# A change to a kernel

A Trainium2 kernel in raw Bass. Each change is traced through the code before it is run; then its result is given, and at the end why.

## The inputs

From the reference program:

~~~python
D_MODEL = 1024
BATCH = 1
SEQ = 512
DEPTH = 2
CHUNK = 64
QBLOCK = 128
EPS = 1e-6
ADA_STD = 0.2
D_FF = 4 * D_MODEL
MIX_A = D_MODEL // 2
POOL_WINDOWS = (2, 4, 8, 16)
POOL_GROUPS = len(POOL_WINDOWS)
POOL_CH = MIX_A // POOL_GROUPS
MIX_B = D_MODEL - MIX_A
SSM_GROUP = 16
SSM_GROUPS = MIX_B // SSM_GROUP
SSM_STATE = 64
DT_MIN = 1e-3
DT_MAX = 1e-1
HEAD_DIM = 64
C_HEADS = (D_MODEL // 2) // HEAD_DIM
D_HEADS = (D_MODEL // 2) // HEAD_DIM
C_W = C_HEADS * HEAD_DIM
D_W = D_HEADS * HEAD_DIM
IDX_HEADS = 8
IDX_DIM = 64
IDX_SCALE = (IDX_HEADS ** -0.5) * (IDX_DIM ** -0.5)
TOPK_MAX = 256
IN_CD_WIDTHS = (C_W, C_W, C_W, IDX_HEADS * IDX_DIM, IDX_DIM, IDX_HEADS, D_W, D_W, D_W)
IN_CD = sum(IN_CD_WIDTHS)
N_EVEN = (DEPTH + 1) // 2
N_ODD = DEPTH // 2
kernel_name = "hybrid_pool_s5_dsa_stickbreak_trunk"
_drawn_inputs = setup_inputs
def setup_inputs(seed: int = 0) -> dict:
    key = jax.random.key(seed)
    ks = jax.random.split(key, 26)
    f32 = jnp.float32
    nrm = lambda k, shape, s: jax.random.normal(k, shape, f32) * s
    D = D_MODEL
    G, P, C = SSM_GROUPS, SSM_STATE, SSM_GROUP
    return {
        "x": nrm(ks[0], (BATCH, SEQ, D), 1.0),
        "c": nrm(ks[1], (BATCH, D), 1.0),
        "norm_g": 1.0 + nrm(ks[2], (DEPTH, 2, D), 0.1),
        "ada_w": nrm(ks[3], (DEPTH, 2, D, 3 * D), ADA_STD * D ** -0.5),
        "ada_b": nrm(ks[4], (DEPTH, 2, 3 * D), 0.01),
        "mlp_w1": nrm(ks[5], (DEPTH, D, D_FF), D ** -0.5),
        "mlp_w2": nrm(ks[6], (DEPTH, D_FF, D), D_FF ** -0.5),
        "ab_w_in": nrm(ks[7], (N_EVEN, D, MIX_A + MIX_B), D ** -0.5),
        "ab_w_out": nrm(ks[8], (N_EVEN, MIX_A + MIX_B, D), (MIX_A + MIX_B) ** -0.5),
        "pool_w": nrm(ks[9], (N_EVEN, POOL_GROUPS, POOL_CH, POOL_CH), POOL_CH ** -0.5),
        "pool_scale": 1.0 + nrm(ks[10], (N_EVEN, MIX_A), 0.1),
        "ssm_lam_re": -0.5 + nrm(ks[11], (N_EVEN, G, P), 0.01),
        "ssm_lam_im": jnp.pi * jnp.arange(P, dtype=f32) + nrm(ks[12], (N_EVEN, G, P), 0.01),
        "ssm_log_dt": jax.random.uniform(ks[13], (N_EVEN, G), f32, math.log(DT_MIN), math.log(DT_MAX)),
        "ssm_b_re": nrm(ks[14], (N_EVEN, G, P, C), (2 * C) ** -0.5),
        "ssm_b_im": nrm(ks[15], (N_EVEN, G, P, C), (2 * C) ** -0.5),
        "ssm_c_re": nrm(ks[16], (N_EVEN, G, C, P), (2 * P) ** -0.5),
        "ssm_c_im": nrm(ks[17], (N_EVEN, G, C, P), (2 * P) ** -0.5),
        "ssm_d": nrm(ks[18], (N_EVEN, MIX_B), 1.0),
        "glu_w": nrm(ks[19], (N_EVEN, MIX_B, MIX_B), MIX_B ** -0.5),
        "glu_b": nrm(ks[20], (N_EVEN, MIX_B), 0.01),
        "cd_w_in": nrm(ks[21], (N_ODD, D, IN_CD), D ** -0.5),
        "cd_w_out": nrm(ks[22], (N_ODD, C_W + D_W, D), (C_W + D_W) ** -0.5),
        "final_g": 1.0 + nrm(ks[23], (D,), 0.1),
    }
def setup_inputs(seed=0):
    import zlib
    import numpy as np
    out = dict(_drawn_inputs(seed))
    spreads = {}
    factors = {'ssm_lam_re': 64.0,
     'ssm_b_re': 3.076,
     'ssm_b_im': 3.373,
     'ssm_c_re': 3.248,
     'ssm_c_im': 3.056,
     'glu_b': 25.979}
    for name, (base, spread) in spreads.items():
        noise = np.random.default_rng([zlib.crc32(name.encode()), seed]).standard_normal(out[name].shape)
        drawn = base * np.exp(spread * noise) if base else spread * noise
        out[name] = __import__('jax').numpy.asarray(drawn.astype(out[name].dtype))
    for name, factor in factors.items():
        out[name] = (out[name] * factor).astype(out[name].dtype)
    return out
~~~

## The kernel

This version passes the check below. Parts that the changes do not touch are left out, as marked.

~~~python
import math
import concourse.bass as bass
from concourse import mybir
ALU = mybir.AluOpType
ACT = mybir.ActivationFunctionType
F32 = mybir.dt.float32
F32R = mybir.dt.float32r
I32 = mybir.dt.int32
AX_X = mybir.AxisListType.X
P = 128
D = 1024
L = 512
KC = D // P
NB = L // P
FF = 4 * D
SQ = KC - 1
SLOT = 256
QUARTERS = 4
QT = FF // QUARTERS // P
EPS = 1e-6
CHUNK = 64
HALF = D // 2
G, S, C = 32, 64, 16
RUN = P // C
NRUN = L // RUN
GT = G // 2
WINDOWS = (2, 4, 8, 16)
PAD = 16
BAND = P + PAD
H, HD = 8, 64
TOPK = 128
IDX_SCALE = (8 ** -0.5) * (64 ** -0.5)
SLOPES = [2.0 ** (-8.0 * (h + 1) / H) for h in range(H)]
UNSEEN = -1.0e30
TAKEN = -3.0e38
FAR = 1.0e30
ADA_Q = 3 * D // 4
ADA_RING = 3
ADA_FIRST = 8
def trunk(nc, x, c, norm_g, ada_w, ada_b, mlp_w1, mlp_w2, ab_w_in, ab_w_out, pool_w, pool_scale,
# ... lines 41 to 43 left out
    def place(name, shape, dt=F32, offset=None):
        size = 4 * math.prod(shape[1:])
        if offset is None:
            offset = cursor[0]
            cursor[0] += (size + 31) // 32 * 32
        return nc.alloc_sbuf_tensor_at(name, shape, dt, offset=offset)
# ... lines 50 to 80 left out
    def lay(at, name, shape, dt=F32):
        t = place(name, shape, dt, offset=at[0])
        at[0] += (4 * math.prod(shape[1:]) + 31) // 32 * 32
        return t
# ... lines 85 to 127 left out
    ua = lay(at, "ua", [P, 4, L])
    v_tok = place("v_tok", [P, NB, HALF], F32, offset=f_at)
    g_tmp = place("g_tmp", [P, GT // 2, RUN + 1, C], F32, offset=at[0])
    ada_acc_b = place("ada_acc_b", [P, ADA_Q], F32, offset=at[0])
# ... lines 132 to 135 left out
    def band(g):
        return work[g // 2][:, g % 2 * (BAND + PAD):g % 2 * (BAND + PAD) + BAND]
    def first_band(g):
        return work[g // 2][:, g % 2 * (BAND + PAD) + BAND:(g % 2 + 1) * (BAND + PAD)]
# ... lines 140 to 157 left out
    def decay(half):
        return work[2 + half][:, 0:GT // 2 * NRUN]
# ... lines 160 to 188 left out
    def probs(step, i):
        if step % 2:
            return probs_b[:, p_at[i]:p_at[i] + (i + 1) * P]
        return work[i][:, 0:(i + 1) * P]
    def score_bank(step, n):
        return bank[(6 if step == 0 else 2) + n % 2]
# ... lines 195 to 198 left out
    psum = nc.alloc_psum_tensor("psum", [P, 8 * L], F32)
    bank = [psum[:, i * L:(i + 1) * L] for i in range(8)]
    u_dram = nc.dram_tensor("u_scratch", (HALF, L), F32, kind="Internal").ap()
    y_dram = nc.dram_tensor("y_scratch", (HALF, L), F32, kind="Internal").ap()
    def sem(name):
        return nc.alloc_semaphore(name)
    def cols(w, c0, n=SLOT):
        return w.rearrange("(k p) n -> p k n", p=P)[:, :, c0:c0 + n]
    slots = []
    AB_IN = len(slots)
    slots += [cols(ab_w_in[0], c0) for c0 in (HALF, HALF + SLOT, 0, SLOT)]
    GLU = len(slots)
    slots += [glu_w[0].rearrange("(k p) n -> p k n", p=P)]
    AB_OUT = len(slots)
    slots += [cols(ab_w_out[0], c0) for c0 in range(0, D, SLOT)]
    MLP = [len(slots)]
    slots += [None] * (8 * QUARTERS)
    CD_IN = len(slots)
    CD = dict(qc=0, kc=512, vc=1024, qi=1536, ki=2048, wi=2112, qd=2120, kd=2632, vd=3144)
# ... lines 218 to 220 left out
        for half in range(1 if name == "ki" else 2):
            cd_slots.append((name, half))
            slots.append(None if name == "ki" else cols(cd_w_in[0], CD[name] + half * SLOT))
    KI = CD_IN + cd_slots.index(("ki", 0))
    CD_OUT = len(slots)
# ... lines 226 to 228 left out
    NSLOT = len(slots)
    INDEX = [(i, h) for i in range(1, NB) for h in range(8)]
    INDEX_GROUP = 4
    index_first = CD_IN + cd_slots.index(("qd", 0))
    def index_group(n, r):
        at_ = 2 * (n - index_first) + r
        if at_ < 0:
            return range(0)
        return range(min(at_ * INDEX_GROUP, len(INDEX)), min((at_ + 1) * INDEX_GROUP, len(INDEX)))
# ... lines 238 to 275 left out
    ada_used = sem("ada_used")
    ada_used_pe = sem("ada_used_pe")
    ada_sum = sem("ada_sum")
    mods_part = sem("mods_part")
    mods_ready = sem("mods_ready")
    small_in = sem("small_in")
# ... lines 282 to 317 left out
    bands = sem("bands")
    v_ps = sem("v_ps")
    v_copied = sem("v_copied")
    c_wide_zero = sem("c_wide_zero")
    c_wide_ready = sem("c_wide_ready")
# ... lines 323 to 378 left out
    def w1_src(layer, q, i):
        return mlp_w1[layer].rearrange("(k p) n -> p k n", p=P)[
            :, :, bass.ds(q * (FF // QUARTERS) + i * SLOT, SLOT)]
    def w2_src(layer, q, i):
        v = mlp_w2[layer].rearrange("(k p) n -> p k n", p=P)
        return v[:, bass.ds(q * QT, QT), i * SLOT:(i + 1) * SLOT]
    ADA_STEPS = 8 * 4
    ADA_EARLY = 8 * 2
    ADA_UNITS = {2: (0, 2 * D, HALF), 3: (0, 2 * D + HALF, HALF)}
    for u in range(4):
        ADA_UNITS[4 + u] = (1, u * ADA_Q, ADA_Q)
    def ada_src(a, qt, k):
        return ada_w[a // 2, a % 2, k * P:(k + 1) * P, bass.ds(qt * ADA_Q, ADA_Q)]
    def y_rows(half, i):
        return y_dram.rearrange("(g c) t -> c g t", c=C)[
            :, half * GT:(half + 1) * GT, i * NRUN:(i + 1) * NRUN]
# ... lines 395 to 398 left out
        def rows(v):
            return v.rearrange("(r c) -> r c", c=P)
# ... lines 401 to 405 left out
        def load(n, src, q=None):
            if n >= 2:
                sp.wait_ge(lo_ready, n - 1 + (0 if q is None else 8 * q))
            dst = raw[n % 2][:, :, :]
            if n == GLU:
                dst = dst.rearrange("p a b -> p (a b)").rearrange("p (k n) -> p k n", k=4)
            sp.dma_start(dst, src).then_inc(raw_in[n % 2], 16)
        def load_first(e):
            if e >= ADA_FIRST:
                sp.wait_ge(ada_used_pe, e - ADA_FIRST + 1)
            part = D if e < 8 else 0
            sp.dma_start(ada_first[:, e % ADA_FIRST, :], ada_w[0, 0, e % 8 * P:(e % 8 + 1) * P, part:part + D])\
              .then_inc(ada_in0[e % ADA_FIRST], 16)
        ada_next = [0]
        def more_ada(count):
            for _ in range(count):
                n = ada_next[0]
                a, c0, w = ADA_UNITS[2 + n // 8]
                if n >= ADA_RING:
                    sp.wait_ge(ada_used, n - ADA_RING + 1)
                sp.dma_start(ada_ring[:, n % ADA_RING, 0:w], ada_w[0, a, n % 8 * P:(n % 8 + 1) * P, c0:c0 + w])\
                  .then_inc(ada_in[n % ADA_RING], 16)
                ada_next[0] += 1
# ... lines 429 to 459 left out
        def quarter(layer, q):
            n0 = MLP[layer]
            for i in range(8):
                load(n0 + i, w1_src(layer, q, i) if i < 4 else w2_src(layer, q, i - 4), q)
                if layer == 0:
                    for e in (2 * i, 2 * i + 1):
                        sp.wait_ge(ada_used, 2 * ADA_STEPS - ADA_EARLY - 16 + e + 1 + 16 * q)
                        sp.dma_start(ada_l1_ring[:, e, :], ada_src(2 + e // 8, q, e % 8))\
                          .then_inc(ada_l1[i], 16)
# ... lines 469 to 479 left out
        for half in range(2):
# ... lines 481 to 487 left out
        def own(ins):
            pool_n[0] += 1
            ins.then_inc(pool_own, 1)
        def settle():
            pool.wait_ge(pool_own, pool_n[0])
# ... lines 493 to 528 left out
        def square_tile(k, wait):
            wait()
            if squares[0]:
                pool.wait_ge(sumsq_ready, squares[0])
            if k == 0:
                ins = pool.tensor_tensor(sumsq[:, :], xT[:, k, :], xT[:, k, :], ALU.mult)
            else:
                own(pool.tensor_tensor(work[3][:, 0:L], xT[:, k, :], xT[:, k, :], ALU.mult))
                settle()
                ins = pool.tensor_tensor(sumsq[:, :], sumsq[:, :], work[3][:, 0:L], ALU.add)
            ins.then_inc(sumsq_ready, 1)
            squares[0] += 1
        for half in range(2):
# ... lines 542 to 552 left out
        def mlp(layer):
            t0 = first_tile[MLP[layer] + 8 * (QUARTERS - 1) + 4]
            for k in range(SQ):
                square_tile(k, lambda: pool.wait_ge(dve_drain, drains[t0 + k][1]))
# ... lines 557 to 565 left out
        def keep_causal(buf, j, signal):
            v = buf[:, z_at[j]:z_at[j] + P]
            ins = pool.affine_select(out=v, in_=v, compare_op=ALU.is_gt, fill=0.0, base=0,
                                     pattern=[[1, P]], channel_multiplier=-1)
            ins.then_inc(signal, 1)
# ... lines 571 to 584 left out
    def _(act):
        def own(ins):
            act_n[0] += 1
            ins.then_inc(act_own, 1)
        def settle():
            act.wait_ge(act_own, act_n[0])
        def rows(v):
            return v.rearrange("(r c) -> r c", c=P)
# ... lines 593 to 600 left out
        def prep(n, q=None):
            m, over = n, 0
            if q is not None:
                over = q
            act.wait_ge(raw_in[n % 2], landed[n] + 64 * over)
            if n >= 2:
                act.wait_ge(tile_done, first_tile[n - 1] + 16 * over)
            w = HD + 8 if n == KI else SLOT
            act.activation(w_hi[n % 2][:, :, 0:w], raw[n % 2][:, :, 0:w], ACT.Copy).then_inc(hi_ready, 1)
        act.wait_ge(params, 1)
        act.activation(sm[:, 0, :], pb[:, 56:72], ACT.Exp).then_inc(setup_act, 1)
# ... lines 612 to 616 left out
        for k in range(KC):
            act.wait_ge(xT_ps, k + 1)
            act.activation(xT[:, k, :], bank[k % 4], ACT.Copy).then_inc(xT_out, 1)
        x_sums = small[:, 52:56]
        for b in range(NB):
# ... lines 622 to 631 left out
        def ada_rows_out(u):
            act.wait_ge(ada_used_pe, 8 * u + 8)
            own(act.activation(first_acc[u][:, 0:HALF], bank[4], ACT.Copy))
            act.activation(first_acc[u][:, HALF:], bank[5], ACT.Copy).then_inc(ada_row, 1)
            settle()
        def f_out(i):
            act.wait_ge(mats_ps, i + 1)
            dst = (e_re, e_im)[i // 4][:, (i % 4) * 4:(i % 4) * 4 + 4, :]
            act.activation(dst.rearrange("p t n -> p (t n)"), bank[2 + i % 2], ACT.Copy).then_inc(mats_out, 1)
        def token_rms(a, last_tile):
            act.preload_act_table(ACT.Sqrt)
            act.wait_ge(dve_drain, drains[last_tile][1])
            act.activation(work[2][:, 0:L], xT[:, KC - 1, :], ACT.Square).then_inc(last_square, 1)
            act.wait_ge(norm_sum, a)
            act.activation(rms_col, bank[5][:, 0:NB], ACT.Sqrt, scale=1.0 / D, bias=eps_t[:, 0:1])\
               .then_inc(norm_rms, 1)
        def modulate(a):
            act.wait_ge(mods_ready, a + 1)
            for k in range(KC):
                if a == 0 and k == 4:
                    prep(1)
                act.wait_ge(xn_ready, 8 * a + k + 1)
                act.activation(h_hi[:, k, :], work[k % 4][:, 0:L], ACT.Identity, bias=mods[:, a, k:k + 1])\
                   .then_inc(hh_ready, 1)
        ada_rows_out(0)
        f_out(0)
        f_out(1)
        act.wait_ge(params_ps, 2)
        for ri in range(2):
            for g2 in range(2):
                part = slice(S * g2, S * g2 + S)
                own(act.activation(cb[ri][part, :, :],
                                   bank[ri].rearrange("p (t g c) -> p g t c", g=2, c=C)[part, g2], ACT.Copy))
        settle()
        act.sem_inc(c_ready, 1)
        f_out(2)
        f_out(3)
        ada_rows_out(1)
        prep(0)
        f_out(4)
        f_out(5)
        modulate(0)
        f_out(6)
        f_out(7)
        def copy_tile(t, dst, src=None, **kw):
            act.wait_ge(tile_done, t + 1)
            act.activation(dst, bank[t % 4] if src is None else src, ACT.Copy, **kw).then_inc(act_drain, 1)
        def u_by_runs():
            act.wait_ge(u_out, 16 * 4)
            act.wait_ge(bd_ready, 1)
            act.wait_ge(turns, 1)
            for m in range(0, RUN, 2):
                j = RUN - 1 - m
                act.dma_start(u_run[m * C:(m + 1) * C, :, :],
                              u_dram.rearrange("(g c) t -> c g t", c=C)[:, :, j * NRUN:(j + 1) * NRUN])\
                   .then_inc(u_in, 16)
        for n in (AB_IN, AB_IN + 1):
            for r in range(2):
                t = first_tile[n] + r
                ct = 2 * (n - AB_IN) + r
                copy_tile(t, ub[:, ct, :, :], bank[t % 4].rearrange("p (k j) -> p j k", j=RUN))
                act.wait_ge(act_drain, drains[t][1])
                act.dma_start(u_dram[ct * P:(ct + 1) * P, :],
                              ub[:, ct, :, :].rearrange("p j k -> p (j k)")).then_inc(u_out, 16)
            prep(n + 2)
        u_by_runs()
        for half in range(2):
            mag = sm[:, 5, half * GT // 2:(half + 1) * GT // 2].unsqueeze(2)
            d_ = decay(half).rearrange("p (t k) -> p t k", k=NRUN)
            own(act.activation(d_, mag.to_broadcast([P, GT // 2, NRUN]), ACT.Copy))
            settle()
            act.activation(d_[:, :, 0:1], mag, ACT.Copy, scale=0.0).then_inc(decay_ready, 1)
        own(act.activation(rot_c[:, :, :], rot_s[:, :, :], ACT.Sin, scale=3.1415925))
        settle()
        own(act.activation(rot_c[:, :, :], rot_c[:, :, :], ACT.Square))
        own(act.activation(rot_s[:, :, :], rot_s[:, :, :], ACT.Sin, scale=6.283185))
        settle()
        act.sem_inc(rot_sin, 1)
        for r in range(2):
            copy_tile(first_tile[AB_IN + 2] + r, ua[:, r, :])
        prep(GLU)
        for i in range(8, 12):
            act.wait_ge(mats_ps, i + 1)
            t = (i - 8) * 4
            act.activation(kr[:, t:t + 4, :].rearrange("p t n -> p (t n)"), bank[i % 2][0:2 * C, :],
                           ACT.Copy).then_inc(mats_out, 1)
        act.wait_ge(mats_out, 12)
        act.wait_ge(toep_zero, 1)
        for m in range(0, RUN, 2):
            for g2 in range(2):
                act.dma_start(
                    toep[m * C:(m + 1) * C, :, :].rearrange("c (t g) n -> c g t n", g=2)[
                        :, g2, :, (RUN - 1 - m) * C:],
                    kr[g2 * C:(g2 + 1) * C, :, 0:(m + 1) * C]).then_inc(toep_in, 16)
        for r in range(2):
            copy_tile(first_tile[AB_IN + 3] + r, ua[:, 2 + r, :])
        prep(AB_OUT)
        act.preload_act_table(ACT.Gelu_apprx_tanh)
        for half in range(2):
            for b in (2 * half, 2 * half + 1):
                act.wait_ge(y_ps, b + 1)
                act.activation(y_run[:, half * GT + b % 2:(half + 1) * GT:2, :],
                               bank[b].rearrange("p (g k) -> p g k", k=NRUN), ACT.Gelu_apprx_tanh)\
                   .then_inc(y_copied, 1)
            act.wait_ge(y_copied, 2 * half + 2)
            for i in range(0, RUN, 2):
                act.dma_start(y_rows(half, i), y_run[i * C:(i + 1) * C, half * GT:(half + 1) * GT, :])\
                   .then_inc(y_out_s[half], 16)
        for b in range(NB):
            act.wait_ge(v_ps, NB)
            act.activation(v_tok[:, b, :], bank[4 + b], ACT.Copy).then_inc(v_copied, 1)
        act.wait_ge(states, 2)
        for ct in range(4):
            act.wait_ge(y_in[ct // 2], 16 * 2)
            act.activation(yg_hi[:, ct, :], y_t[:, ct, :], ACT.Copy).then_inc(gelu_hi, 1)
            if ct == 1:
                act.preload_act_table(ACT.Sigmoid)
                for g in range(4):
                    act.wait_ge(pool_ps, g + 1)
                    act.activation(h_hi[:, g, :], bank[4 + g], ACT.Identity, scale=pb[:, 16 + g:17 + g])\
                       .then_inc(cat_hi, 1)
        for m in range(4):
            t = first_tile[GLU] + m
            act.wait_ge(tile_done, t + 1)
            act.activation(gate_t[:, m, :], bank[t % 4], ACT.Sigmoid, bias=pb[:, 20 + m:21 + m])\
               .then_inc(act_drain, 1)
        for m in range(4):
            act.wait_ge(cat_mid, m + 1)
            act.activation(h_hi[:, 4 + m, :], cat_f[:, m, :], ACT.Copy).then_inc(cat_hi, 1)
        for n in range(AB_OUT, MLP[0]):
            prep(n + 1)
        token_rms(1, first_tile[MLP[0]] - 1)
        modulate(1)
        def quarter(layer, q, last=False):
            n0, t0 = MLP[layer], first_tile[MLP[layer]]
            a0 = 32 * layer
            for i in range(8):
                if not (last and i == 7):
                    prep(n0 + i + 1, q)
                if i < 4:
                    for r in range(2):
                        t = 2 * i + r
                        act.wait_ge(tile_done, t0 + t + 1 + 16 * q)
                        if t >= 2:
                            act.wait_ge(a_ready, a0 + t - 1 + 8 * q)
                        act.activation(work[t % 2][:, 0:L], bank[(t0 + t) % 4], ACT.Relu)\
                           .then_inc(act_drain, 1)
                        act.wait_ge(act_drain, drains[t0 + t][1] + 8 * q)
                        act.activation(a_hi[:, t, :], work[t % 2][:, 0:L], ACT.Square)\
                           .then_inc(square_done, 1)
        with act.Fori(0, QUARTERS) as q:
            quarter(0, q)
        token_rms(2, first_tile[CD_IN] - 1)
        modulate(2)
        def index_relu(group):
            for cnt in group:
                i, h = INDEX[cnt]
                act.wait_ge(idx_ps, cnt + 1)
                if cnt >= 2:
                    act.wait_ge(idx_acc, cnt - 1)
                act.activation(work[cnt % 2][:, 0:(i + 1) * P], bank[4 + cnt % 4][:, 0:(i + 1) * P],
                               ACT.Relu).then_inc(idx_rel, 1)
        def out_hi(pair):
            for tile, b, signal in ((pair, 7, oc_ps), (4 + pair, 6, o_ps)):
                act.wait_ge(signal, 2 * pair + 2)
                act.activation(h_hi[:, tile, :], bank[b], ACT.Copy).then_inc(cat_hi, 1)
        def z_copies(step, blocks):
            z = z_sb[step % 3]
            if step >= 3:
                act.wait_ge(o_ps, step - 2)
            for j in blocks:
                act.wait_ge(z_ps, NB * step + j + 1)
                act.activation(z[:, z_at[j]:z_at[j] + (NB - j) * P], score_bank(step, j)[:, 0:(NB - j) * P],
                               ACT.Copy).then_inc(z_copied, 1)
        def prob_exps(step, order):
            for n in order:
                i = NB - 1 - n
                act.wait_ge(max_ready, NB * step + n + 1)
                act.activation(probs(step, i), probs(step, i), ACT.Exp, bias=small[:, i:i + 1],
                               accum_out=small[:, 8 + i:9 + i]).then_inc(p_exp, 1)
        def soft_logs(step):
            s_ = sp_sb[step % 2]
            act.wait_ge(z_abs, step + 1)
            own(act.activation(s_[:, :], s_[:, :], ACT.Exp, scale=-1.0))
            settle()
            act.activation(s_[:, :], s_[:, :], ACT.Ln, bias=eps_t[:, 1:2]).then_inc(z_soft, 1)
        for j, (name, half) in enumerate(cd_slots):
            n = CD_IN + j
            prep(n + 1)
            t0 = first_tile[n]
            if n == CD_OUT - 1:
                act.preload_act_table_set("natural_log_exp_and_others")
            if name == "ki":
                copy_tile(t0, ki_t[0:HD, :], bank[t0 % 4][0:HD, :])
                own(act.activation(ki_t[HD:, :], bank[t0 % 4][0:HD, :], ACT.Copy))
                settle()
                copy_tile(t0 + 1, wi_row[HD:HD + 8, :], bank[t0 % 4][HD:HD + 8, :], scale=IDX_SCALE)
            elif name in ("vd", "vc"):
                for b in range(NB):
                    copy_tile(t0 + b, qk[name][:, b, half * SLOT:(half + 1) * SLOT],
                              bank[(t0 + b) % 4][:, 0:SLOT])
# ... lines 833 to 837 left out
            else:
                dst = qi_t if name == "qi" else qk[name]
                for r in range(2):
                    copy_tile(t0 + r, dst[:, 2 * half + r, :], scale=HD ** -0.5 if name in ("qd", "qc") else 1.0)
                    if n == index_first and r == 0:
                        act.wait_ge(wi_ps, 1)
                        act.activation(wi_t[:, :, :].rearrange("p b h -> p (b h)"), bank[7][:, 0:NB * 8],
                                       ACT.Copy).then_inc(wi_ready, 1)
                    index_relu(index_group(n, r))
        soft_logs(0)
        for step in range(1, H + 1):
            if step < H:
                z_copies(step, range(2 if step == 1 else NB))
            for n in range(NB):
# ... lines 852 to 855 left out
                act.activation(pT[:, 0:i + 1, i * P:(i + 1) * P],
                               bank[n % 2][:, 0:(i + 1) * P].rearrange("p (j q) -> p j q", q=P),
                               ACT.Copy).then_inc(t_copied, 1)
            if step == 1:
                z_copies(step, range(2, NB))
# ... lines 861 to 886 left out
        for half in range(2):
            for b in range(0, NB, 2):
                act.wait_ge(fin_ps, NB * half + b + 1)
                act.activation(y_out[:, b, half * HALF:(half + 1) * HALF], bank[NB * (1 - half) + b], ACT.Copy,
                               scale=out_rms[:, b:b + 1]).then_inc(fin_act, 1)
    @block.vector
    def _(dve):
        def own(ins):
            dve_n[0] += 1
            ins.then_inc(dve_own, 1)
        def settle():
            dve.wait_ge(dve_own, dve_n[0])
        def tt(o, a, b, op):
            own(dve.tensor_tensor(o, a, b, op))
            settle()
        def ts(o, a, s1, s2, op0, op1=ALU.bypass):
            own(dve.tensor_scalar(o, a, s1, s2, op0, op1))
            settle()
        def stt(o, a, s1, b, op0, op1):
            own(dve.scalar_tensor_tensor(out=o, in0=a, scalar=s1, in1=b, op0=op0, op1=op1))
            settle()
# ... lines 908 to 921 left out
        def ada_steps(count):
            for _ in range(count):
                ada_step()
# ... lines 925 to 944 left out
        DT, LRDT, TH, RED, MAG, MAG8, SIN, SINH, COS, AR, AI, DEN, RD, X1, X2, ZR, ZI, K_, CU, SU, \
            PH, RS = (0, 1, 2, 3, 4, 5, 6, 7, 8, 9, 10, 11, 12, 13, 14, 15, 16, 17, 18, 19, 20, 21)
        def v(i):
            return sm[:, i, :]
        lr, li = pb[:, 24:40], pb[:, 40:56]
        M, A, SB = ALU.mult, ALU.add, ALU.subtract
# ... lines 951 to 1006 left out
        def token_rstd(a):
            dve.wait_ge(norm_rms, a + 1)
            own(dve.reciprocal(rms_col, rms_col))
            settle()
            for b in range(NB):
                dve.tensor_scalar(rstd[:, b * P:(b + 1) * P], ident[:, :], rms_col[:, b:b + 1], None, M)\
                   .then_inc(norm_diag, 1)
        def first_scales():
            dve.wait_ge(ada_sum, 1)
            own(dve.tensor_tensor(mods[:, 0, 8:16], bank[7][:, 0:8], pa[:, 40:48], A))
            settle()
            dve.scalar_tensor_tensor(out=mods[:, 0, 8:16], in0=mods[:, 0, 8:16], scalar=1.0,
                                     in1=pa[:, 0:8], op0=A, op1=M).then_inc(first_scale, 1)
        def first_shifts():
            dve.wait_ge(ada_sum, 2)
            dve.tensor_tensor(mods[:, 0, 0:8], bank[5][:, 0:8], pa[:, 32:40], A).then_inc(mods_ready, 1)
            dve.wait_ge(mods_ready, 1)
            dve.wait_ge(first_scale, 1)
            dve.sem_inc(mods_part, 2)
        def ada_collect(u):
            a, c0, w = ADA_UNITS[u]
            c0, w = c0 // P, w // P
            dve.wait_ge(ada_sum, u + 1)
            dve.tensor_tensor(mods[:, a, c0:c0 + w], bank[7][:, 0:w],
                              pa[:, 32 + a * 24 + c0:32 + a * 24 + c0 + w], A).then_inc(mods_part, 1)
        def ada_scale(a, parts):
            dve.wait_ge(mods_part, parts)
            dve.scalar_tensor_tensor(out=mods[:, a, 8:16], in0=mods[:, a, 8:16], scalar=1.0,
                                     in1=pa[:, a * 8:a * 8 + 8], op0=A, op1=M).then_inc(mods_ready, 1)
            dve.wait_ge(mods_ready, a + 1)
        def ada_gate(a, parts):
            dve.wait_ge(mods_part, parts)
            own(dve.tensor_scalar(mods[:, a, 16:24], mods[:, a, 16:24], 1.0, None, A))
            settle()
# ... lines 1041 to 1051 left out
        def fb(b):
            return b[:, :, :].unsqueeze(2).to_broadcast([P, GT, RUN, C])
        def fp(p):
            return p[:, :, 0:RUN].unsqueeze(3).to_broadcast([P, GT, RUN, C])
# ... lines 1056 to 1066 left out
        def prep(n, q=None):
            dve.wait_ge(hi_ready, n + 1 + (0 if q is None else 8 * q))
            w = HD + 8 if n == KI else SLOT
            dve.tensor_tensor(w_lo[n % 2][:, :, 0:w], raw[n % 2][:, :, 0:w],
                              w_hi[n % 2][:, :, 0:w].bitcast(F32), SB).then_inc(lo_ready, 1)
        prep(0)
        def scaled(a, k):
            dve.scalar_tensor_tensor(out=work[k % 4][:, 0:L], in0=xT[:, k, :], scalar=mods[:, a, 8 + k:9 + k],
                                     in1=bank[6], op0=M, op1=M).then_inc(xn_ready, 1)
        def modulate(a):
            dve.wait_ge(rstd_ready, a + 1)
            scaled(a, 0)
            for k in range(KC):
                if k + 1 < KC:
                    scaled(a, k + 1)
                dve.wait_ge(hh_ready, 8 * a + k + 1)
                dve.scalar_tensor_tensor(out=h_lo[:, k, :], in0=work[k % 4][:, 0:L], scalar=mods[:, a, k:k + 1],
                                         in1=h_hi[:, k, :].bitcast(F32), op0=A, op1=SB).then_inc(h_ready, 1)
# ... lines 1085 to 1103 left out
        def by_channel(c_t, n=0, w=GT):
            return c_t[:, n:n + w, :].unsqueeze(2).to_broadcast([P, w, RUN + 1, C])
        def by_power(p_t, n=0, w=GT):
            return p_t[:, n:n + w, :].unsqueeze(3).to_broadcast([P, w, RUN + 1, C])
# ... lines 1108 to 1126 left out
            def flat(t):
                return t[:, half * GT // 2:(half + 1) * GT // 2, :].rearrange("p t k -> p (t k)")
# ... lines 1129 to 1147 left out
        for half in range(2):
# ... lines 1149 to 1182 left out
        def residual(t, k, a, q=None):
            over = 0 if q is None else q
            dve.wait_ge(tile_done, t + 1 + 16 * over)
            dve.scalar_tensor_tensor(out=xT[:, k, :], in0=bank[t % 4], scalar=mods[:, a, 16 + k:17 + k],
                                     in1=xT[:, k, :], op0=M, op1=A).then_inc(dve_drain, 1)
# ... lines 1188 to 1203 left out
        def quarter(layer, q, last=False):
            n0, t0 = MLP[layer], first_tile[MLP[layer]]
            a0 = 32 * layer
            for i in range(8):
# ... lines 1208 to 1237 left out
                if layer == 0 and i % 4 == 3:
                    s = i // 4
                    dve.wait_ge(ada_sum, 8 + s + 1 + 2 * q)
                    dve.tensor_tensor(mods[:, 2 + s, bass.ds(q * 6, 6)], bank[7][:, 0:6],
                                      pa[:, bass.ds(q * 6 + 32 + (2 + s) * 24, 6)], A).then_inc(mods_part, 1)
        with dve.Fori(0, QUARTERS) as q:
            quarter(0, q)
# ... lines 1245 to 1250 left out
        def block_score(i):
            return score[:, sc_at[i]:sc_at[i] + (i + 1) * P]
# ... lines 1253 to 1271 left out
        def take_round(i):
            own(dve.max(out=top8, in_=block_score(i)))
            settle()
            own(dve.match_replace(out=block_score(i), in_to_replace=top8, in_values=block_score(i),
                                  imm_value=TAKEN))
            settle()
# ... lines 1278 to 1291 left out
        def out_lo(pair):
            for r, (tile, b) in enumerate(((pair, 7), (4 + pair, 6))):
                dve.wait_ge(cat_hi, 8 + 2 * pair + r + 1)
                dve.tensor_tensor(h_lo[:, tile, :], bank[b], h_hi[:, tile, :].bitcast(F32), SB)\
                   .then_inc(cat_ready, 1)
        def softplus_sum(head):
            dve.wait_ge(z_soft, head + 1)
            dve.scalar_tensor_tensor(out=sp_sb[head % 2][:, :], in0=z_sb[head % 3][:, :], scalar=0.0,
                                     in1=sp_sb[head % 2][:, :], op0=ALU.max, op1=A).then_inc(sp_diag, 1)
# ... lines 1301 to 1319 left out
        def score_norms(step):
            dve.wait_ge(p_exp, NB * (step + 1))
            own(dve.reciprocal(small[:, 12:12 + NB], small[:, 8:8 + NB]))
            settle()
            for n in range(NB):
                i = NB - 1 - n
                dve.tensor_scalar(probs(step, i), probs(step, i), small[:, 12 + i:13 + i], None, M)\
                   .then_inc(p_ready, 1)
        for j, (name, half) in enumerate(cd_slots):
# ... lines 1329 to 1373 left out
        for half in range(2):
# ... lines 1375 to 1379 left out
    def _(pe):
        def mm(o, lhsT, rhs, start, stop, **kw):
            return nc.tensor.matmul(o, lhsT, rhs, start=start, stop=stop, **kw)
        def transpose(o, in_):
            n = in_.shape[0]
            return nc.tensor.transpose(o, in_, ident[0:n, 0:n])
        def product(o, w, x_, first, last):
            (w_h, w_l), (x_h, x_l) = w, x_
            mm(o, w_h, x_h, first, False)
            mm(o, w_h, x_l, False, False)
            return mm(o, w_l, x_h, False, last)
# ... lines 1391 to 1404 left out
        def ada_pair(e):
            for r in range(2):
                pe.wait_ge(ada_in0[(e + r) % ADA_FIRST], 16 * ((e + r) // ADA_FIRST + 1))
            for turn in range(2):
                for r in range(2):
                    part = (turn + r) % 2
                    last = mm(bank[4 + part][S * r:S * r + S, :], c_wide[:, (e + r) % 8, :],
                              ada_first[:, (e + r) % ADA_FIRST, part * HALF:(part + 1) * HALF],
                              e % 8 == 0, e % 8 == 6, skip_group_check=True)
                    if turn:
                        last.then_inc(ada_used_pe, 1)
        def ada_columns(u):
            pe.wait_ge(ada_row, u + 1)
            for j in range(KC):
                last = mm(bank[7 - 2 * u][:, j:j + 1], first_acc[u][:, j * P:(j + 1) * P], ones[:, 0:1],
                          True, True)
            last.then_inc(ada_sum, 1)
        pe.wait_ge(x_in, 16)
        for k in range(KC):
# ... lines 1424 to 1427 left out
            last.then_inc(xT_ps, 1)
        def ada_sums(value, unit, q=None):
            pe.wait_ge(mods_part, unit)
            pe.wait_ge(ada_used, value - ADA_EARLY)
            acc = ada_acc_b if q is None and unit % 2 else ada_acc
            for j in range(6 if q is not None else ADA_UNITS[unit][2] // P):
                last = mm(bank[7][:, j:j + 1], acc[:, j * P:(j + 1) * P], ones[:, 0:1], True, True)
            last.then_inc(ada_sum, 1)
        def idle_products(count):
            for _ in range(count):
                mm(bank[4][:, 0:P], ident[:, :], ident[:, :], True, True)
        def norm(a):
            def token_sums(squares, first):
                for b in range(NB):
                    last_ = mm(bank[5][:, b:b + 1], squares[:, b * P:(b + 1) * P], ones[:, 0:1],
                               first and b == 0, not first and b == NB - 1, skip_group_check=True)
                return last_
# ... lines 1445 to 1451 left out
        def spread(a):
            for b in range(NB):
                pe.wait_ge(norm_diag, NB * a + b + 1)
                last_ = mm(bank[6][:, b * P:(b + 1) * P], ones[:, :], rstd[:, b * P:(b + 1) * P],
                           b == 0, b == NB - 1, skip_group_check=True)
            last_.then_inc(rstd_ready, 1)
        def f_transposes(i):
            if i >= 2:
                pe.wait_ge(mats_out, i - 1)
            f = (f_re, f_im)[i // 4]
            for r in range(4):
                t = (i % 4) * 4 + r
                last = transpose(bank[2 + i % 2][:, r * P:(r + 1) * P],
                                 f[:, t, :, :].rearrange("p m c -> p (m c)"))
            last.then_inc(mats_ps, 1)
        pe.wait_ge(c_wide_ready, 1)
        pe.wait_ge(params, 1)
        pe.wait_ge(xT_out, KC)
        for e in range(0, 8, 2):
            ada_pair(e)
        ada_columns(0)
        ada_pair(8)
        pe.wait_ge(f_ready, 1)
        f_transposes(0)
        f_transposes(1)
        ada_pair(10)
        pe.wait_ge(cn_in, 16 * 4)
        for ri in range(2):
            for b in range(4):
                last = transpose(bank[ri][:, b * P:(b + 1) * P],
                                 c_nat[ri][:, b, :, :].rearrange("p w s -> p (w s)"))
        last.then_inc(params_ps, 1)
        ada_pair(12)
        f_transposes(2)
        f_transposes(3)
        spread(0)
        ada_pair(14)
        ada_columns(1)
        pe.wait_ge(f_ready, 2)
        f_transposes(4)
        f_transposes(5)
        def slot_ready(n, q=None):
            pe.wait_ge(lo_ready, n + 1 + (0 if q is None else 8 * q))
        def tile_free(t, q=None):
            if t >= 4:
                by_dve, count = drains[t - 4]
                pe.wait_ge(dve_drain if by_dve else act_drain, count + (0 if q is None else 8 * q))
        def weight(n, k, c0, w=P):
            return w_hi[n % 2][:, k, c0:c0 + w], w_lo[n % 2][:, k, c0:c0 + w]
        def h(k, c0=0, w=L):
            return h_hi[:, k, c0:c0 + w], h_lo[:, k, c0:c0 + w]
        def tile(n, t, r, q=None, moving=h):
            tile_free(t, q)
            for k in range(8):
                last = product(bank[t % 4], weight(n, k, r * P), moving(k), k == 0, k == 7)
            last.then_inc(tile_done, 1)
        def first_tiles(n, t, ready, value, q=None, moving=h):
            for r in range(2):
                tile_free(t + r, q)
            for k in range(8):
                pe.wait_ge(ready, value(k))
                for r in range(2):
                    last = product(bank[(t + r) % 4], weight(n, k, r * P), moving(k), k == 0, k == 7)
                    if k == 7:
                        last.then_inc(tile_done, 1)
        def plain_slots(n0, count, ready, base):
            for n in range(n0, n0 + count):
                slot_ready(n)
                if n == n0:
                    first_tiles(n, first_tile[n], ready, lambda k: base + k + 1)
                else:
                    for r in range(2):
                        tile(n, first_tile[n] + r, r)
        def injections():
            pe.wait_ge(u_in, 16 * RUN)
            pe.wait_ge(mods_part, 2)
            for g in range(G):
                t, p0 = g // 2, S * (g % 2)
                for e_, b0 in ((e_re, 4), (e_im, 6)):
                    o = bank[b0 + t // 8][p0:p0 + S, (t % 8) * NRUN:(t % 8 + 1) * NRUN]
                    last = mm(o, e_[:, t, p0:p0 + S], u_run[:, g, :], True, True)
            last.then_inc(inj_ps, 1)
        slot_ready(AB_IN)
        pe.wait_ge(c_ready, 1)
        first_tiles(AB_IN, first_tile[AB_IN], h_ready, lambda k: k + 1)
        f_transposes(6)
        f_transposes(7)
        for n in (AB_IN + 1, AB_IN + 2):
            slot_ready(n)
            if n == AB_IN + 1:
                pe.wait_ge(mats_out, 8)
            for r in range(2):
                tile(n, first_tile[n] + r, r)
        injections()
        pe.wait_ge(g_ready, 1)
        pe.wait_ge(skip_ready, 1)
        pe.wait_ge(act_drain, drains[first_tile[AB_IN + 3] - 1][1])
        for i in range(8, 12):
            if i >= 10:
                pe.wait_ge(mats_out, i - 1)
            for r in range(4):
                t = (i - 8) * 4 + r
                o = bank[i % 2][0:2 * C, r * P:(r + 1) * P]
                for n_, (b_, g_) in enumerate(((bd[0], g_re), (bd[1], g_ni))):
                    mm(o, b_[:, t, :], g_[:, t, 0:RUN, :].rearrange("p m c -> p (m c)"), n_ == 0 and r == 0, False,
                       skip_group_check=True)
            t = (i - 8) * 4
            mm(bank[i % 2][0:2 * C, :].rearrange("p (t n) -> p t n", n=P)[:, :, 0:C], ident[0:2 * C, 0:2 * C],
               skip_d[:, t:t + 4, :], False, True, skip_group_check=True).then_inc(mats_ps, 1)
        slot_ready(AB_IN + 3)
        for r in range(2):
            tile(AB_IN + 3, first_tile[AB_IN + 3] + r, r)
        pe.wait_ge(toep_in, 16 * 2 * RUN)
        def y_at(g):
            t = g // 2
            return bank[2 * (t // 8) + g % 2][:, (t % 8) * NRUN:(t % 8 + 1) * NRUN]
        def toep_outputs(half):
            for g in range(half * GT, (half + 1) * GT):
                mm(y_at(g), toep[:, g, :], u_run[:, g, :], g % GT < 2, False, skip_group_check=True)
        def state_outputs(t):
            for g_, b_ in ((g_re, s_t1), (g_ni, s_t2)):
                for g2 in range(2):
                    part = slice(S * g2, S * g2 + S)
                    last_ = mm(y_at(2 * t + g2)[:, 1:], g_[part, t, 1:, :].rearrange("p m c -> p (m c)"),
                               b_[part, t, 0:NRUN - 1], False, t % 8 == 7 and g_ is g_ni, skip_group_check=True)
                    if t % 8 == 7 and g_ is g_ni:
                        last_.then_inc(y_ps, 1)
        def half_outputs(half):
            toep_outputs(half)
            pe.wait_ge(states, half + 1)
            for t in range(half * GT // 2, (half + 1) * GT // 2):
                state_outputs(t)
        half_outputs(0)
        pe.wait_ge(act_drain, drains[first_tile[GLU] - 1][1])
        half_outputs(1)
        pe.wait_ge(inj_read, 2)
        ada_sums(8 * 3, 2)
        pe.wait_ge(poolw_in, 16)
        pe.wait_ge(mods_part, 3)
        for b in range(NB):
            for g in range(4):
                last = mm(bank[4 + b][:, g * P:(g + 1) * P], ua[:, g, b * P:(b + 1) * P], pool_w_t[:, g, :],
                          g == 0, g == 3, skip_group_check=True)
            last.then_inc(v_ps, 1)
        pe.wait_ge(bands, 1)
        pe.wait_ge(v_copied, NB)
        for g in range(4):
            d_cols = slice(g * P, (g + 1) * P)
            o = bank[4 + g]
            mm(o[:, 0:PAD], v_tok[:, 0, d_cols], first_band(g), True, False, skip_group_check=True)
            mm(o[:, PAD:BAND], v_tok[:, 0, d_cols], band(g)[:, PAD:], False, False, skip_group_check=True)
            for b in range(1, NB):
                w = min(BAND, L - b * P)
                last = mm(o[:, b * P:b * P + w], v_tok[:, b, d_cols], band(g)[:, 0:w], False, b == NB - 1,
                          skip_group_check=True)
            last.then_inc(pool_ps, 1)
        pe.wait_ge(cat_ready, 4)
        ada_sums(8 * 4, 3)
        slot_ready(GLU)
        pe.wait_ge(y_copied, 4)
        glu_h = w_hi[GLU % 2][:, :, :].rearrange("p a b -> p (a b)").rearrange("p (k n) -> p k n", k=4)
        glu_l = w_lo[GLU % 2][:, :, :].rearrange("p a b -> p (a b)").rearrange("p (k n) -> p k n", k=4)
        t = first_tile[GLU]
        for m in range(4):
            tile_free(t + m)
        for k in range(4):
            pe.wait_ge(gelu_lo, k + 1)
            for m in range(4):
                last = product(bank[(t + m) % 4],
                               (glu_h[:, k, m * P:(m + 1) * P], glu_l[:, k, m * P:(m + 1) * P]),
                               (yg_hi[:, k, :], yg_lo[:, k, :]), k == 0, k == 3)
                if k == 3:
                    last.then_inc(tile_done, 1)
        pe.wait_ge(cat_ready, 4)
        ada_sums(8 * 5, 4)
        for i in range(4):
            n = AB_OUT + i
            slot_ready(n)
            if i == 0:
                first_tiles(n, first_tile[n], cat_ready, lambda k: k + 1)
            else:
                for r in range(2):
                    tile(n, first_tile[n] + r, r)
                    if r == 0:
                        ada_sums(8 * (5 + i), 4 + i)
        norm(1)
        def a(k):
            return a_hi[:, k, :], a_lo[:, k, :]
        def quarter(layer, q):
            n0, t0 = MLP[layer], first_tile[MLP[layer]]
            a0 = 32 * layer
            for i in range(8):
                slot_ready(n0 + i, q)
                t, moving = t0 + 2 * i, h if i < 4 else a
                if i == 0:
                    first_tiles(n0, t, h_ready, lambda k: 8 * (2 * layer + 1) + k + 1, q)
                elif i == 4:
                    first_tiles(n0 + 4, t, a_ready, lambda k: a0 + k + 1 + 8 * q, q, a)
                else:
                    for r in range(2):
                        tile(n0 + i, t + r, r, q, moving)
                if layer == 0 and i % 4 == 3:
                    ada_sums(2 * ADA_STEPS + 8 * (i // 4 + 1) + 16 * q, 8 + i // 4 + 2 * q, q)
        with pe.Fori(0, QUARTERS) as q:
            quarter(0, q)
        norm(2)
        def index_products(group):
            for cnt in group:
                i, hh = INDEX[cnt]
                if cnt == 3:
                    pe.wait_ge(wi_ready, 1)
                if cnt >= 4:
                    pe.wait_ge(idx_rel, cnt - 3)
                p0 = HD * (hh % 2)
                mm(bank[4 + cnt % 4][:, 0:(i + 1) * P], qi_t[p0:p0 + HD, hh // 2, i * P:(i + 1) * P],
                   ki_t[p0:p0 + HD, 0:(i + 1) * P], True, True).then_inc(idx_ps, 1)
        def stick_cat(pair):
            return 8 + 2 * pair + 2
        qd, kd, vd, qc, kc, vc = (qk[x_] for x_ in ("qd", "kd", "vd", "qc", "kc", "vc"))
        def stick_head(step):
            return step ^ 1
        def scores(step, n):
            i, j = NB - 1 - n, n
            if step or n >= 2:
                pe.wait_ge(s_used, NB * step + n - 1)
            if step >= 2 or n >= 2:
                pe.wait_ge(z_copied, NB * step + n - 1)
            hs = stick_head(step)
            p0, p1, t = HD * (step % 2), HD * (hs % 2), step // 2
            mm(bank[4 + n % 2][:, 0:(i + 1) * P], qc[p0:p0 + HD, t, i * P:(i + 1) * P],
               kc[p0:p0 + HD, t, 0:(i + 1) * P], True, True).then_inc(s_ps, 1)
            mm(score_bank(step, n)[:, 0:(NB - j) * P], kd[p1:p1 + HD, t, j * P:(j + 1) * P],
               qd[p1:p1 + HD, t, j * P:], True, True).then_inc(z_ps, 1)
        def prob_transposes(pr):
            for n in range(NB):
                i = NB - 1 - n
                pe.wait_ge(p_ready, NB * pr + n + 1)
                if n >= 2:
                    pe.wait_ge(t_copied, NB * pr + n - 1)
                elif pr:
                    pe.wait_ge(r_used, NB * (pr - 1) + n + 3)
                for j in range(i + 1):
                    last = transpose(bank[n % 2][:, j * P:(j + 1) * P], probs(pr, i)[:, j * P:(j + 1) * P])
                last.then_inc(t_ps, 1)
# ... lines 1696 to 1727 left out
        for j, (name, half) in enumerate(cd_slots):
# ... lines 1729 to 1805 left out
        def out_sums(squares, first):
            for b in range(NB):
                o = bank[2][:, 3 * P + b:3 * P + b + 1]
                last_ = mm(o, squares[:, b * P:(b + 1) * P], ones[:, 0:1], first and b == 0,
                           not first and b == NB - 1, skip_group_check=True)
            return last_
        def scaled_transposes(half, b):
            for r in range(NB):
                k = NB * half + r
                if b == 0:
                    pe.wait_ge(dve_drain, last_residual[k][1])
                last_ = mm(bank[NB * (1 - half) + b][:, r * P:(r + 1) * P], xT[:, k, b * P:(b + 1) * P],
                           g_diag[:, k, :], r == 0, r == NB - 1, skip_group_check=True)
            last_.then_inc(fin_ps, 1)
# ... lines 1820 to 1833 left out
INPUTS = ["x", "c", "norm_g", "ada_w", "ada_b", "mlp_w1", "mlp_w2", "ab_w_in", "ab_w_out", "pool_w",
          "pool_scale", "ssm_lam_re", "ssm_lam_im", "ssm_log_dt", "ssm_b_re", "ssm_b_im", "ssm_c_re",
          "ssm_c_im", "ssm_d", "glu_w", "glu_b", "cd_w_in", "cd_w_out", "final_g"]
def kernel(**inputs):
# ... lines 1838 to 1842 left out
    for name in INPUTS:
        a = np.ascontiguousarray(inputs[name])
        arrays[f"in_{name}"] = a
        args.append(nc.dram_tensor(f"in_{name}", a.shape, mybir.dt.from_np(a.dtype),
                                   kind="ExternalInput").ap())
    out = nc.dram_tensor("out", (1, L, D), F32, kind="ExternalOutput")
# ... lines 1849 to 1852 left out
~~~

## The check

Each version is built for the chip and then run in the instruction-level simulator with its race detector on. The run must end, and the outputs must be finite and agree with the reference within bounds. A version can fail by a data race, a semaphore race, a deadlock, NaN or inf, wrong values, a read of memory that it has not written, or a refusal by the build. The simulator fills memory that was never written with NaN and refuses most reads of bytes that still belong to an earlier tile. The race detector takes semaphore waits and drains, with what follows from them, as order. Queue order serves between TensorE's matmuls and transposes, except in the row-tile case below; on another engine it does not order a compute instruction's write after an earlier compute instruction's read, whatever the distance. It also counts as data races, when nothing orders them, two engines on one PSUM bank and 32-partition quadrant, reads included; two matmuls from different row tiles of one tiling mode into one bank and quadrant; and two Pool instructions in which different Q7 cores both read or both write the same 16 partitions, the cores being counted from each operand's start partition. A wait on an engine's compute instruction covers its earlier compute instructions. Most reads of SBUF or PSUM bytes last written under another tensor's name are refused, padding included.

## Change 1, to the kernel above

~~~diff
--- before.py
+++ after.py
@@ -737,9 +737,10 @@
             for i in range(0, RUN, 2):
                 act.dma_start(y_rows(half, i), y_run[i * C:(i + 1) * C, half * GT:(half + 1) * GT, :])\
                    .then_inc(y_out_s[half], 16)
-        for b in range(NB):
-            act.wait_ge(v_ps, NB)
-            act.activation(v_tok[:, b, :], bank[4 + b], ACT.Copy).then_inc(v_copied, 1)
+            if half == 0:
+                for b in range(NB):
+                    act.wait_ge(v_ps, NB)
+                    act.activation(v_tok[:, b, :], bank[4 + b], ACT.Copy).then_inc(v_copied, 1)
         act.wait_ge(states, 2)
         for ct in range(4):
             act.wait_ge(y_in[ct // 2], 16 * 2)
@@ -1542,7 +1543,6 @@
                 pe.wait_ge(mats_out, 8)
             for r in range(2):
                 tile(n, first_tile[n] + r, r)
-        injections()
         pe.wait_ge(g_ready, 1)
         pe.wait_ge(skip_ready, 1)
         pe.wait_ge(act_drain, drains[first_tile[AB_IN + 3] - 1][1])
@@ -1558,6 +1558,7 @@
             t = (i - 8) * 4
             mm(bank[i % 2][0:2 * C, :].rearrange("p (t n) -> p t n", n=P)[:, :, 0:C], ident[0:2 * C, 0:2 * C],
                skip_d[:, t:t + 4, :], False, True, skip_group_check=True).then_inc(mats_ps, 1)
+        injections()
         slot_ready(AB_IN + 3)
         for r in range(2):
             tile(AB_IN + 3, first_tile[AB_IN + 3] + r, r)
@@ -1583,16 +1584,16 @@
                 state_outputs(t)
         half_outputs(0)
         pe.wait_ge(act_drain, drains[first_tile[GLU] - 1][1])
-        half_outputs(1)
         pe.wait_ge(inj_read, 2)
-        ada_sums(8 * 3, 2)
         pe.wait_ge(poolw_in, 16)
-        pe.wait_ge(mods_part, 3)
         for b in range(NB):
             for g in range(4):
                 last = mm(bank[4 + b][:, g * P:(g + 1) * P], ua[:, g, b * P:(b + 1) * P], pool_w_t[:, g, :],
                           g == 0, g == 3, skip_group_check=True)
             last.then_inc(v_ps, 1)
+        half_outputs(1)
+        ada_sums(8 * 3, 2)
+        pe.wait_ge(mods_part, 3)
         pe.wait_ge(bands, 1)
         pe.wait_ge(v_copied, NB)
         for g in range(4):
~~~

### Trace

1. The hunks in order.
 - ACT: the four copies bank[4+b] to v_tok[:, b, :] (wait v_ps, inc v_copied) move from after both Gelu halves to the end of half 0.
 - PE: `injections()` (banks 4 to 7, u_in, mods_part, inj_ps) leaves its place before `pe.wait_ge(g_ready, 1)`.
 - PE: it returns after the four mats groups i = 8..11 (banks 0 and 1), before `slot_ready(AB_IN + 3)`.
 - PE: the pool products (banks 4 to 7, v_ps) now precede `half_outputs(1)`. `ada_sums(8 * 3, 2)` (bank 7) and `wait_ge(mods_part, 3)` now follow both.

2. Could ACT and PE wait on each other? In half 0 ACT waits y_ps 1 and 2. `state_outputs` increments y_ps for g2 = 0 and 1 at t = 7, giving 2 after `half_outputs(0)`. ACT then waits v_ps 4, which PE raises before `half_outputs(1)`. Half 1 needs y_ps 3 and 4, from t = 15. PE's `v_copied` wait follows `half_outputs(1)`, whose printed wait is states 2. No cycle appears among the printed lines.

3. Does moving the injections starve g_ready? PE now waits g_ready before raising inj_ps. The DVE lines that raise g_ready and wait inj_ps are left out; the helpers `by_channel` and `by_power` for the g tables stand before the `for half in range(2)` state loop. Nothing printed makes g_ready depend on inj_ps, and the hidden part is not guessed at.

4. The old position of the injections also waited `u_in` >= 128, which implied bd_ready through ACT. Do the mats products lose that for their read of bd[0]? They wait act_drain for tile first_tile[AB_IN+3]-1 = 5. ACT drains tile 5 after `u_by_runs()`, which contains `act.wait_ge(bd_ready, 1)`. A wait on ACT's tile 5 copy carries the `bd_ready` wait that ACT passed before it, so bd is ordered. Tiles 4 and 5 occupy banks 0 and 1, which the same wait frees.

5. The injections still wait u_in 128 and mods_part 2, and write banks 4 to 7. mods_part 2 comes after `first_shifts` has read bank 5 and `first_scales` bank 7. Tiles 6 and 7 sit in banks 2 and 3. ACT's kr writes wait mats_ps 9 and later; whether kr shares bytes with e_re is not printed.

6. Pool products: `inj_read` 2 frees banks 4 to 7 from the injection reads. Their input ua comes from ACT tiles 4 to 7; `act_drain` through first_tile[GLU]-1 = 7 covers all four copies. b = 0 fills bank 4, b = 1 bank 5, and b = 3 fills all of bank 7, 512 columns. The v_tok write now needs only v_ps 4, not states 2; what shares its bytes at f_at lies in left-out lines.

7. Who may touch bank 7 between that product and its copy? Formerly ada_sums(24, 2) wrote bank 7, DVE's `ada_collect` read it, and PE waited mods_part 3 before the v products. Now v goes in first, then `half_outputs(1)`, then ada_sums. Its lines: `pe.wait_ge(mods_part, unit)` with unit 2; `pe.wait_ge(ada_used, value - ADA_EARLY)`, 24 - 16 = 8. ADA_UNITS[2] has width 512, so four products write bank[7][:, 0:1] to [:, 3:4].

8. Is ACT's `v_tok[:, 3, :]` read of bank[7] ordered before them? PE's first `pe.wait_ge(v_copied, NB)` stands after ada_sums. Waits between the v products and ada_sums are states 2, mods_part 2 and ada_used 8. act_drain's last value is for tile 7, before v. mods_part 2 was met before the injections. states comes from the vector scan, and nothing printed makes that scan wait on the v copies or on y_copied; its body is partly left out. So PE writes columns 0 to 3 of bank 7 on partitions 0 to 127 while ACT may be reading it or has not begun.

9. Could time or queue order close it? ACT may still be at b = 0, or issuing its four y_rows DMAs, while PE runs half 1. TensorE and ScalarE are separate queues, and the Trainium skill's PSUM page requires semaphore guarding by bank × quadrant, since collisions are not arbitrated. DVE's `ada_collect(2)`, waiting only ada_sum 3, reads bank 7 too, adding a second unordered pair with ACT's copy.

10. A late copy would also carry ada sums in v_tok's first four columns of block 3, but the unordered access is met first. The later band products into banks 4 to 7 do wait v_copied 4 and mods_part 3, so they are covered. Weighing these, the expected failure is a data race on PSUM bank 7 between ada_sums and the v_tok copy. A hidden DVE wait ordering states after v_copied, or a deadlock on g_ready, is the smaller possibility.

Verdict before the run: it fails with a data race (chance of passing: 5 in 100).

### Result

The version failed with a data race.

~~~text
PsumBankConflict: PSUM bank conflict (core 0): PE WRITE(psum) and the earlier Activation READ(psum) both use PSUM bank 7, partitions 0-31, and nothing orders them: the earlier instruction is Activation instruction #105 and engine PE is only synchronized with Activation instructions through #94.
Prior Instruction I-1176 : ACT Activation wait:S[v_ps]>=4 out=[dt.float32@v_tok_111_set+1536:[[2048, 128], [1, 512]]] in=[dt.float32@psum_set+3584:[[4096, 128], [1, 512]], 0, 1, 0] func=ActivationFunctionType.Copy  update:S[v_copied]++1
Current Instruction I-4602 :  PE Matmult wait:S[ada_used]>=8 out=[dt.float32@psum_set+3584:[[4096, 128], [1, 1]]] in=[dt.float32@ones_61_set:[[128, 128], [1, 1]], dt.float32@ada_acc_59_set:[[768, 128], [1, 128]]] start_tensor_calc=True stop_tensor_calc=True tile_size=(128, 128) tile_position=(0, 0) 
~~~

## Trying a fix

Step 8 found it: ACT #105, `v_tok[:, 3, :]` from `bank[7]`, against PE I-4602, the first matmul of `ada_sums(8 * 3, 2)`, with ACT known only through #94. The wait for `v_copied` must stand before `ada_sums`; there it also orders step 9's DVE read.

~~~diff
--- before.py
+++ after.py
@@ -1593,8 +1593,8 @@
             last.then_inc(v_ps, 1)
         half_outputs(1)
+        pe.wait_ge(v_copied, NB)
         ada_sums(8 * 3, 2)
         pe.wait_ge(mods_part, 3)
         pe.wait_ge(bands, 1)
-        pe.wait_ge(v_copied, NB)
         for g in range(4):
             d_cols = slice(g * P, (g + 1) * P)
~~~

`v_copied` 4 puts all four ACT reads before the bank 7 sums, and the band products still follow it. No cycle is printed: ACT needs `y_ps` 2 and `v_ps` 4, both raised before `half_outputs(1)`. The failing run already reached the sums and copies. What remains is a left-out line that took `v_ps` or `v_copied` as proof of `states` 2 or of the second Gelu half; that is the smaller risk. Chance of passing: 84 in 100.

The patched version passed the check.

The pass confirms that the `v_copied` wait, moved ahead of `ada_sums(8 * 3, 2)`, closes the fault and that no second one hid behind it in the check; the patched version was not run on a chip. It cures rather than quiets: PE really waits for ACT. It gives up the overlap of these sums with the four copies. Moving `ada_sums` alone behind the old wait would not serve: `pe.wait_ge(mods_part, 3)` stands before that wait, and by the printed lines `ada_collect(2)` gives the third count only after `ada_sum` 3, which these sums raise.

## Why change 1 failed

The deciding rule is in the Trainium skill's PSUM page: two engines on one bank and quadrant must be ordered, and the chip neither arbitrates nor stalls. An overlap there would raise `PSUM_COLLISION` and give wrong reads; a copy later than the matmul would take ada sums. Whether they meet in time is not run. Before the change, `ada_sums` preceded the pool products, with `pe.wait_ge(mods_part, 3)` between.

The trace in hindsight. The forecast was right. Step 8 decided it, by listing the PE waits after the pool products and finding none tied to ACT's copy of block 3. Step 9's second pair is not named by the message, and the place of the call of `ada_collect(2)` is left out, so it stays an inference from the printed lines; the patched version orders it in any case, since `ada_sum` 3 now follows `v_copied` 4. The passing run settles, for the check, the doubts about `g_ready` in step 3, kr and e_re in step 5, and the bytes at `f_at` in step 6. Steps 3, 5, 6 and 8 leaned on left-out lines; the message settles step 8's. The tile numbers in steps 4 to 6 assume two tiles per slot, as `first_tile` is not printed.

To carry over. When matmuls that fill a PSUM bank move ahead of another use of that bank, check that the later TensorE write is ordered after the reads that drain the bank, by a wait on the draining engine's semaphore or by a chain of waits that leads back to those reads; a wait placed after that write does not protect it.
